# A change to a kernel

A Trainium2 kernel in Tile. Each change is traced through the code before it is run; then its result is given, and at the end why.

## The reference

~~~python
import jax
import jax.numpy as jnp
from jax import lax
import numpy as np
D_MODEL = 1024
BATCH = 1
SEQ = 512
DEPTH = 1
GRID_W = 64
HEAD_DIM = 64
NA_HEADS = 8
NA_WIN_H = 8
NA_WIN_W = 16
GQA_HEADS = 8
GQA_KV_HEADS = 2
Q_BLOCK = 128
ROPE_THETA = 10000.0
PEER_HEADS = 8
PEER_NKEYS = 128
PEER_EXPERTS = PEER_NKEYS * PEER_NKEYS
PEER_QDIM = 256
PEER_HALF = PEER_QDIM // 2
PEER_TOPK = 16
PEER_CHUNK = 128
EPS = 1e-6
NA_WIDTH = NA_HEADS * HEAD_DIM
GQA_Q_WIDTH = GQA_HEADS * HEAD_DIM
GQA_KV_WIDTH = GQA_KV_HEADS * HEAD_DIM
IN_SPLITS = (NA_WIDTH, NA_WIDTH, NA_WIDTH, GQA_Q_WIDTH, GQA_KV_WIDTH, GQA_KV_WIDTH, D_MODEL, D_MODEL)
IN_WIDTH = sum(IN_SPLITS)
IN_SPLIT_POINTS = tuple(int(p) for p in np.cumsum(IN_SPLITS)[:-1])
kernel_name = "hybrid_natten_gqa_peer_encoder"
def rmsnorm(x, g):
    xf = x.astype(jnp.float32)
    y = xf * lax.rsqrt(jnp.mean(xf * xf, axis=-1, keepdims=True) + EPS)
    return (y * g.astype(jnp.float32)).astype(x.dtype)
def neighbourhood_attention(q, k, v, rpb):
    b, s, h, dh = q.shape
    rows = s // GRID_W
    kh = min(NA_WIN_H, rows)
    q = q.reshape(b, rows, GRID_W, h, dh)
    k = k.reshape(b, rows, GRID_W, h, dh)
    v = v.reshape(b, rows, GRID_W, h, dh)
    r = jnp.arange(rows)
    row_start = jnp.clip(r - kh // 2, 0, rows - kh)
    key_rows = row_start[:, None] + jnp.arange(kh)[None, :]
    k_g = k[:, key_rows]
    v_g = v[:, key_rows]
    c = jnp.arange(GRID_W)
    col_start = jnp.clip(c - NA_WIN_W // 2, 0, GRID_W - NA_WIN_W)
    in_win = (c[None, :] >= col_start[:, None]) & (c[None, :] < col_start[:, None] + NA_WIN_W)
    dr = key_rows - r[:, None] + (NA_WIN_H - 1)
    dc = jnp.clip(c[None, :] - c[:, None], -(NA_WIN_W - 1), NA_WIN_W - 1) + (NA_WIN_W - 1)
    bias = rpb[:, dr[:, None, :, None], dc[None, :, None, :]].astype(jnp.float32)
    scores = jnp.einsum("brqhd,brkwhd->bhrqkw", q, k_g).astype(jnp.float32) * (dh ** -0.5) + bias[None]
    scores = jnp.where(in_win[:, None, :], scores, -jnp.inf)
    probs = jax.nn.softmax(scores.reshape(b, h, rows, GRID_W, kh * GRID_W), axis=-1)
    probs = probs.reshape(b, h, rows, GRID_W, kh, GRID_W).astype(v.dtype)
    out = jnp.einsum("bhrqkw,brkwhd->brqhd", probs, v_g)
    return out.reshape(b, s, h * dh)
def _rotate(x, ang):
    half = x.shape[-1] // 2
    x1, x2 = x[..., :half], x[..., half:]
    cos = jnp.cos(ang)[None, :, None, :]
    sin = jnp.sin(ang)[None, :, None, :]
    return jnp.concatenate([x1 * cos - x2 * sin, x2 * cos + x1 * sin], axis=-1)
def axial_rope(x):
    b, s, h, dh = x.shape
    sec = dh // 2
    nf = sec // 2
    t = jnp.arange(s)
    inv = ROPE_THETA ** (-jnp.arange(nf, dtype=jnp.float32) / nf)
    ang_r = (t // GRID_W).astype(jnp.float32)[:, None] * inv[None, :]
    ang_c = (t % GRID_W).astype(jnp.float32)[:, None] * inv[None, :]
    xf = x.astype(jnp.float32)
    out = jnp.concatenate([_rotate(xf[..., :sec], ang_r), _rotate(xf[..., sec:], ang_c)], axis=-1)
    return out.astype(x.dtype)
def gqa_attention(q, k, v):
    b, s, h, dh = q.shape
    hkv = k.shape[2]
    grp = h // hkv
    nblk = s // Q_BLOCK
    qb = q.reshape(b, nblk, Q_BLOCK, hkv, grp, dh).transpose(1, 0, 2, 3, 4, 5)
    scale = dh ** -0.5
    def block(qblk):
        sc = jnp.einsum("bqngd,bknd->bngqk", qblk, k).astype(jnp.float32) * scale
        p = jax.nn.softmax(sc, axis=-1).astype(v.dtype)
        return jnp.einsum("bngqk,bknd->bqngd", p, v)
    out = lax.map(block, qb)
    return out.transpose(1, 0, 2, 3, 4, 5).reshape(b, s, h * dh)
def peer(xn, w_q, sub_keys, u, v):
    b, s, d = xn.shape
    t = b * s
    xt = xn.reshape(t, d)
    q = (xt @ w_q).reshape(t, PEER_HEADS, 2, PEER_HALF)
    sc = jnp.einsum("thpc,hpnc->thpn", q, sub_keys).astype(jnp.float32)
    top_s, top_i = lax.top_k(sc, PEER_TOPK)
    cand_s = (top_s[:, :, 0, :, None] + top_s[:, :, 1, None, :]).reshape(t, PEER_HEADS, PEER_TOPK * PEER_TOPK)
    cand_i = (top_i[:, :, 0, :, None] * PEER_NKEYS + top_i[:, :, 1, None, :]).reshape(t, PEER_HEADS, PEER_TOPK * PEER_TOPK)
    best_s, best_pos = lax.top_k(cand_s, PEER_TOPK)
    idx = jnp.take_along_axis(cand_i, best_pos, axis=-1)
    gate = jax.nn.softmax(best_s, axis=-1)
    nchunk = t // PEER_CHUNK
    x_c = xt.reshape(nchunk, PEER_CHUNK, d)
    i_c = idx.reshape(nchunk, PEER_CHUNK, PEER_HEADS * PEER_TOPK)
    g_c = gate.reshape(nchunk, PEER_CHUNK, PEER_HEADS * PEER_TOPK)
    def chunk(args):
        xc, ic, gc = args
        uc = u[ic]
        act = jnp.einsum("cd,ced->ce", xc, uc).astype(jnp.float32)
        hid = (jax.nn.gelu(act, approximate=False) * gc).astype(xc.dtype)
        return jnp.einsum("ce,ced->cd", hid, v[ic])
    out = lax.map(chunk, (x_c, i_c, g_c))
    return out.reshape(b, s, d)
def setup_inputs(seed: int = 0) -> dict:
    key = jax.random.key(seed)
    ks = jax.random.split(key, 16)
    f32 = jnp.float32
    nrm = lambda k, shape, scale: jax.random.normal(k, shape, f32) * scale
    return {
        "x": nrm(ks[0], (BATCH, SEQ, D_MODEL), 1.0),
        "norm1_g": 1.0 + nrm(ks[1], (DEPTH, D_MODEL), 0.1),
        "w_in": nrm(ks[2], (DEPTH, D_MODEL, IN_WIDTH), D_MODEL ** -0.5),
        "na_rpb": nrm(ks[3], (DEPTH, NA_HEADS, 2 * NA_WIN_H - 1, 2 * NA_WIN_W - 1), 0.5),
        "gqa_q_norm_g": 1.0 + nrm(ks[4], (DEPTH, HEAD_DIM), 0.1),
        "gqa_k_norm_g": 1.0 + nrm(ks[5], (DEPTH, HEAD_DIM), 0.1),
        "w_proj_a": nrm(ks[6], (DEPTH, NA_WIDTH, D_MODEL), NA_WIDTH ** -0.5),
        "w_proj_b": nrm(ks[7], (DEPTH, GQA_Q_WIDTH, D_MODEL), GQA_Q_WIDTH ** -0.5),
        "w_out": nrm(ks[8], (DEPTH, D_MODEL, D_MODEL), D_MODEL ** -0.5),
        "norm2_g": 1.0 + nrm(ks[9], (DEPTH, D_MODEL), 0.1),
        "peer_w_q": nrm(ks[10], (DEPTH, D_MODEL, PEER_HEADS * PEER_QDIM), D_MODEL ** -0.5),
        "peer_sub_keys": nrm(ks[11], (DEPTH, PEER_HEADS, 2, PEER_NKEYS, PEER_HALF), PEER_HALF ** -0.5),
        "peer_u": nrm(ks[12], (DEPTH, PEER_EXPERTS, D_MODEL), D_MODEL ** -0.5),
        "peer_v": nrm(ks[13], (DEPTH, PEER_EXPERTS, D_MODEL), PEER_HEADS ** -0.5),
        "norm_f_g": 1.0 + nrm(ks[14], (D_MODEL,), 0.1),
    }
def reference(x, norm1_g, w_in, na_rpb, gqa_q_norm_g, gqa_k_norm_g, w_proj_a, w_proj_b, w_out,
              norm2_g, peer_w_q, peer_sub_keys, peer_u, peer_v, norm_f_g):
    b, s, _ = x.shape
    for l in range(DEPTH):
        h = rmsnorm(x, norm1_g[l])
        proj = h @ w_in[l]
        qa, ka, va, qb, kb, vb, ga, gb = jnp.split(proj, IN_SPLIT_POINTS, axis=-1)
        ya = neighbourhood_attention(
            qa.reshape(b, s, NA_HEADS, HEAD_DIM),
            ka.reshape(b, s, NA_HEADS, HEAD_DIM),
            va.reshape(b, s, NA_HEADS, HEAD_DIM),
            na_rpb[l])
        qh = axial_rope(rmsnorm(qb.reshape(b, s, GQA_HEADS, HEAD_DIM), gqa_q_norm_g[l]))
        kh = axial_rope(rmsnorm(kb.reshape(b, s, GQA_KV_HEADS, HEAD_DIM), gqa_k_norm_g[l]))
        yb = gqa_attention(qh, kh, vb.reshape(b, s, GQA_KV_HEADS, HEAD_DIM))
        merged = jax.nn.sigmoid(ga) * (ya @ w_proj_a[l]) + jax.nn.sigmoid(gb) * (yb @ w_proj_b[l])
        x = x + merged @ w_out[l]
        x = x + peer(rmsnorm(x, norm2_g[l]), peer_w_q[l], peer_sub_keys[l], peer_u[l], peer_v[l])
    return rmsnorm(x, norm_f_g)
_drawn_inputs = setup_inputs
def setup_inputs(seed=0):
    import zlib
    import numpy as np
    out = dict(_drawn_inputs(seed))
    spreads = {}
    factors = {'gqa_q_norm_g': 4.656, 'gqa_k_norm_g': 4.395}
    for name, (base, spread) in spreads.items():
        noise = np.random.default_rng([zlib.crc32(name.encode()), seed]).standard_normal(out[name].shape)
        drawn = base * np.exp(spread * noise) if base else spread * noise
        out[name] = jnp.asarray(drawn.astype(out[name].dtype))
    for name, factor in factors.items():
        out[name] = (out[name] * factor).astype(out[name].dtype)
    return out
~~~

## The kernel

This version passes the check below. Parts that the changes do not touch are left out, as marked.

~~~python
from contextlib import ExitStack
import numpy as np
import concourse.bass as bass
import concourse.bacc as bacc
import concourse.tile as tile
from concourse import mybir
from concourse.masks import make_identity
from concourse._compat import with_exitstack
F32 = mybir.dt.float32
F32R = mybir.dt.float32r
I32 = mybir.dt.int32
U32 = mybir.dt.uint32
# ... lines 13 to 15 left out
AX = mybir.AxisListType
PSUM = bass.MemoryType.PSUM
DRAM = bass.MemoryType.DRAM
P = 128
S = 512
D = 1024
NT = 4
KD = 8
H = 8
DH = 64
NK = 128
TOPK = 16
EPS = 1e-6
# ... lines 29 to 36 stand in the diff
CAND = ((0, 16), (16, 8), (24, 5), (29, 4), (33, 3))
NCAND = 50
@with_exitstack
def tile_block(ctx, tc, x, out, g1, g2, gfr, gq, gk, w_in, w_a, w_b, w_o, w_q,
               rpb, keys, u_rows, u_blk, v_blk, rope_c, rope_s, mask, iota):
# ... lines 42 to 44 left out
    vec = nc.vector
    pool = nc.gpsimd
    const = ctx.enter_context(tc.tile_pool(name="const", bufs=1))
    wp = ctx.enter_context(tc.tile_pool(name="wp", bufs=4))
    xp = ctx.enter_context(tc.tile_pool(name="xp", bufs=1))
# ... lines 50 to 70 stand in the diff
        act(hi, src, AF.Copy, scale=scale)
        if isinstance(scale, float) and scale == 1.0:
            vec.tensor_tensor(out=lo, in0=src, in1=hi.bitcast(F32), op=ALU.subtract)
        else:
            vec.scalar_tensor_tensor(out=lo, in0=src, scalar=scale, in1=hi.bitcast(F32),
                                     op0=ALU.mult, op1=ALU.subtract)
    def acc3(ps, pairs, pin=False):
# ... lines 78 to 84 left out
    def rstd_of(ss, n, width, p, dst=None):
        m = p.tile([P, n], F32, name="ms")
        vec.tensor_scalar(out=m, in0=ss, scalar1=1.0 / width, scalar2=EPS, op0=ALU.mult, op1=ALU.add)
        r = p.tile([P, n], F32, name="rstd") if dst is None else dst
        t = p.tile([P, n], F32, name="rt")
        act(r, m, AF.Sqrt)
        vec.reciprocal(out=r, in_=r)
        vec.tensor_tensor(out=t, in0=r, in1=r, op=ALU.mult)
        vec.tensor_tensor(out=t, in0=t, in1=m, op=ALU.mult)
        vec.tensor_scalar(out=t, in0=t, scalar1=-0.5, scalar2=1.5, op0=ALU.mult, op1=ALU.add)
        vec.tensor_tensor(out=r, in0=r, in1=t, op=ALU.mult)
        return r
    dp = ctx.enter_context(tc.tile_pool(name="dp", bufs=1, space=DRAM))
    bdram = dp.tile([H, P, 512], F32, name="bdram")
    gdram = dp.tile([P, TD // CH, P * CH], F32, name="gdram")
    def rstd_int(ss, shape, width, p, tag):
        m = p.tile(shape, F32, name="rm" + tag)
        vec.tensor_scalar(out=m, in0=ss, scalar1=1.0 / width, scalar2=EPS, op0=ALU.mult, op1=ALU.add)
        r = p.tile(shape, F32, name="rr" + tag)
        t = p.tile(shape, F32, name="rt" + tag)
        vec.tensor_copy(out=t, in_=m.bitcast(I32))
        vec.tensor_scalar(out=r.bitcast(I32), in0=t, scalar1=-0.5, scalar2=1597463007.0,
                          op0=ALU.mult, op1=ALU.add)
        vec.tensor_scalar(out=m, in0=m, scalar1=-0.5, scalar2=None, op0=ALU.mult)
        for _ in range(4):
            vec.tensor_tensor(out=t, in0=r, in1=r, op=ALU.mult)
            vec.tensor_tensor(out=t, in0=t, in1=m, op=ALU.mult)
            vec.scalar_tensor_tensor(out=r, in0=t, scalar=1.5, in1=r, op0=ALU.add, op1=ALU.mult)
        return r
    x_t = xp.tile([P, NT, D], F32, name="x_t")
    nc.sync.dma_start(x_t[:, 0], x[0:P])
# ... lines 116 to 128 stand in the diff
            for k in range(4):
                nc.tensor.transpose(ps[:, k * P:(k + 1) * P],
                                    src[:, (kk * 4 + k) * P:(kk * 4 + k + 1) * P], ident)
            sl = (slice(None), slice(kk * 4, kk * 4 + 4), slice(tt * P, (tt + 1) * P))
            split(xh[sl], xl[sl], ps.rearrange("p (k t) -> p k t", k=4))
    def proj_T(piece, eng=pool):
        hi, lo = load_split(piece, eng)
        ps = psm.tile([P, S], F32, name="ps_mm")
# ... lines 137 to 144 stand in the diff
            for k in range(KD):
                hi, lo = pieces[k // 4]
                sl = slice((k % 4) * 256, (k % 4 + 1) * 256)
                lh, ll = lhs(k, tt)
# ... lines 149 to 154 stand in the diff
    with ExitStack() as pa:
# ... lines 156 to 199 stand in the diff
            g5 = g.rearrange("p (s h f) -> p s h f", s=2, h=2)
            for hf in range(2):
                for sec in range(2):
                    o = sec * 32 + hf * 16
# ... lines 204 to 217 left out
        def stack_T(stk, dst, tt):
            ps = psa.tile([P, S], F32, name="ps_t")
            for j in range(4):
                nc.tensor.transpose(ps[:, j * P:(j + 1) * P], stk[:, j].bitcast(F32), ident)
            for j in range(4):
# ... lines 223 to 281 stand in the diff
                lhs = qs[h % 4][:, qt * P:(qt + 1) * P]
                mm(ps, lhs, kkh[kv], start=True, stop=False)
                mm(ps, lhs, kkl[kv], start=False, stop=True)
                nm = sm.tile([P, 1], F32, name="nm")
# ... lines 286 to 292 stand in the diff
                vec.reciprocal(out=ri, in_=sm_)
                vec.tensor_scalar(out=pr_, in0=pr_, scalar1=ri, scalar2=None, op0=ALU.mult)
                pt = psa.tile([P, S], F32, name="ps_t")
                for kt in range(NT):
                    nc.tensor.transpose(pt[:, kt * P:(kt + 1) * P], pr_[:, kt * P:(kt + 1) * P], ident)
                split(pth[:, :, q2 * P:(q2 + 1) * P], ptl[:, :, q2 * P:(q2 + 1) * P],
                      pt.rearrange("p (k q) -> p k q", k=NT))
            po = psa.tile([P, S], F32, name="ps_o")
            for kt in range(NT):
# ... lines 302 to 318 stand in the diff
                    pool.tensor_tensor(
                        out=bias[:, hh, kd].rearrange("p (r c) -> p r c", r=8),
                        in0=bv[:, :, off:off + 32],
                        in1=msk[:, kd].rearrange("p (r c) -> p r c", r=8), op=ALU.add)
# ... lines 323 to 341 left out
            for qt in range(NT):
                ws = WSTART[qt]
                ps = psa.tile([P, S], F32, name="ps_s")
                for hh in range(2):
                    lhs = qS[hh][:, qt * P:(qt + 1) * P]
# ... lines 347 to 353 stand in the diff
                    vec.tensor_tensor_reduce(
                        out=sb[:, hh * 256:(hh + 1) * 256].rearrange("p (c r) -> p c r", r=8),
                        in0=ps[:, hh * 256:(hh + 1) * 256].rearrange("p (c r) -> p c r", r=8),
                        in1=bias[:, hh, KIND[qt]].rearrange("p (r c) -> p c r", r=8),
                        scale=1.0, scalar=-3.0e38, op0=ALU.add, op1=ALU.max,
                        accum_out=mx[:, hh:hh + 1])
                vec.tensor_scalar(out=nm, in0=mx, scalar1=-1.0, scalar2=None, op0=ALU.mult)
                for hh in range(2):
                    act(sb[:, hh * 256:(hh + 1) * 256], sb[:, hh * 256:(hh + 1) * 256], AF.Exp,
                        bias=nm[:, hh:hh + 1], accum_out=sums[:, qt, hh:hh + 1])
# ... lines 364 to 370 stand in the diff
                    vec.tensor_copy(out=pts, in_=pt)
                for hh in range(2):
                    for kt in range(2):
# ... lines 374 to 377 left out
                        else:
                            v = vs[:, qt - 1 + kt]
                        hc = (2 * c + hh) * DH
                        mm(po[:, qt * P + hh * DH:qt * P + (hh + 1) * DH],
                           pts[:, (hh * 2 + kt) * P:(hh * 2 + kt + 1) * P], v[:, hc:hc + DH],
# ... lines 383 to 389 stand in the diff
            for tt in range(NT):
# ... lines 391 to 443 stand in the diff
                               wt[1][:, base + k * P:base + (k + 1) * P], y[k][0], y[k][1])
                              for k in range(4)])
# ... lines 446 to 454 stand in the diff
                return mer[k][0][:, tt * P:(tt + 1) * P], mer[k][1][:, tt * P:(tt + 1) * P]
            def emit_x(tt, ps, blk=blk):
                xs = x_t[:, tt, blk * 256:(blk + 1) * 256]
# ... lines 458 to 464 stand in the diff
            r = rstd_of(st, 1, D, sm, rs3 if tt == ND else None)
            xn = pm.tile([P, D], F32, name="xn")
# ... lines 467 to 473 stand in the diff
    codeV = gp.tile([P, P], I32, name="codeV")
    gateG = gp.tile([P, P], F32, name="gateG")
    gelu_bl = []
    def layer1(j, keep, eng, pin=False):
        uh, ul = load_split(u_blk[j], eng)
        ps = psm.tile([P, S], F32, name="ps_mm")
        acc3(ps[:, :TD], [(uh[:, k * P:(k + 1) * P], ul[:, k * P:(k + 1) * P],
                           xh[:, k, :TD], xl[:, k, :TD]) for k in range(KD)], pin)
# ... lines 482 to 493 stand in the diff
        vec.tensor_copy(out=iox, in_=iota_t[:, :NCAND].unsqueeze(2).broadcast_to([P, NCAND, TOPK]))
        def topk(vals, idx, src, w):
            vec.max(out=vals[:, 0:8], in_=src)
            vec.max_index(out=idx[:, 0:8], in_max=vals[:, 0:8], in_values=src)
# ... lines 498 to 512 left out
        def scores(h):
# ... lines 514 to 522 left out
            for t2 in range(2):
                ps = psb.tile([P, S], F32, name="ps_s", bufs=4)
                for z in range(4):
                    tt, half = t2 * 2 + z // 2, z % 2
# ... lines 527 to 531 left out
        def select(sc, n, bvs, cds):
# ... lines 533 to 550 left out
            for z in range(n):
                eq = sp.tile([P, NCAND, TOPK], BF16, name="eq")
                vec.tensor_tensor(out=eq, in0=iox, in1=bf[:, z].unsqueeze(1).broadcast_to([P, NCAND, TOPK]),
                                  op=ALU.is_equal)
                eqc = sp.tile([P, NCAND, TOPK], F32, name="eqc")
                pool.tensor_tensor(out=eqc, in0=eq,
# ... lines 557 to 579 stand in the diff
                if nbl[0] < NB:
                    gelu_bl.append(layer1(nbl[0], blp, eng, pin))
                    nbl[0] += 1
        for h in range(H):
            sc = scores(h)
            select(sc, NT, lambda z: bv[:, z, h], lambda z: codes[:, z, h])
# ... lines 586 to 613 stand in the diff
                t = ch * CH + t4 * 4
                pk = ijg[t // P]
                c = t % P
                oi = stp.tile([P, 4, P], F32, name="oh_i")
                oj = stp.tile([P, 4, P], F32, name="oh_j")
                bc = lambda z: ijb[t // P][:, z, c:c + 4]
# ... lines 620 to 632 stand in the diff
                    bj = stp.tile([P, P, 4], BF16, name="bh_j")
                    vec.tensor_tensor(out=bj, in0=io4, in1=bc(1).unsqueeze(1).broadcast_to([P, P, 4]),
                                      op=ALU.is_equal)
                    act(oj, bj.rearrange("p i t -> p t i"), AF.Copy)
                ps = psb.tile([P, S], F32, name="ps_s", bufs=4)
                for z in range(4):
                    mm(ps[:, z * P:(z + 1) * P], oi[:, z], oj[:, z], start=True, stop=True)
# ... lines 640 to 658 stand in the diff
    yg = gp.tile([P, D], F32, name="yg")
# ... lines 660 to 670 stand in the diff
        hh = dq.tile([P, TD], F32R, name="hh")
        hl = dq.tile([P, TD], F32R, name="hl")
# ... lines 673 to 679 stand in the diff
            for st_, mv in ((hh, vh), (hh, vl), (hl, vh)):
                for hf in range(2):
                    mm(accs[tt][hf], st_[:, ts_], mv[:, hf * S:(hf + 1) * S],
                       start=j == 0 and st_ is hh and mv is vh,
# ... lines 684 to 686 left out
    def gather_u(p):
# ... lines 688 to 692 left out
        vec.scalar_tensor_tensor(out=jk, in0=t, scalar=1.0, in1=xg, op0=ALU.mult, op1=ALU.mult,
                                 accum_out=actg[:, p:p + 1])
# ... lines 695 to 699 left out
        vec.scalar_tensor_tensor(out=yg, in0=t, scalar=hidg[:, p:p + 1], in1=yg, op0=ALU.mult, op1=ALU.add)
    def act_g(b):
        sl = slice(b * 16, (b + 1) * 16)
        act(hidg[:, sl], actg[:, sl], AF.Gelu)
        vec.tensor_tensor(out=hidg[:, sl], in0=hidg[:, sl], in1=gateG[:, sl], op=ALU.mult)
# ... lines 705 to 723 left out
                pv += 1
    while pv < P:
# ... lines 726 to 747 stand in the diff
    inv = (np.float32(10000.0) ** (-np.arange(16, dtype=np.float32) / np.float32(16))).astype(np.float32)
    ar = r.astype(np.float32)[:, None] * inv[None]
# ... lines 750 to 753 left out
    mask = np.zeros((P, 3, 8, 32), np.float32)
    for kd, qt in ((0, 1), (1, 0), (2, 3)):
        qc = qt * 16 + np.arange(P) // 8
        kc = WSTART[qt] // 8 + np.arange(32)
        st = np.clip(qc - 8, 0, 48)
# ... lines 759 to 768 left out
def _arrays(x, norm1_g, w_in, na_rpb, gqa_q_norm_g, gqa_k_norm_g, w_proj_a, w_proj_b, w_out,
# ... lines 770 to 778 left out
    qa, ka, va, qb, kb, vb, ga, gb = np.split(w, np.cumsum([512, 512, 512, 512, 128, 128, 1024])[:], axis=1)
# ... lines 780 to 782 left out
    for nm, w in (("w_a", w_proj_a), ("w_b", w_proj_b)):
# ... lines 784 to 786 left out
    rp = np.asarray(na_rpb)[0]
# ... lines 788 to 812 left out
~~~

## The check

Each version is built for the chip and then run in the instruction-level simulator with its race detector on. The run must end, and the outputs must be finite and agree with the reference within bounds. A version can fail by a data race, a semaphore race, a deadlock, NaN or inf, wrong values, a read of memory that it has not written, or a refusal by the build. The simulator fills memory that was never written with NaN and refuses most reads of bytes that still belong to an earlier tile. Tile gives a tile its slot at its first write; tiles of one tag take their slots in the order in which the code first writes them, while other ready work may be reordered; a deadlock over slots is found when the kernel is built.

## Change 1, to the kernel above

~~~diff
--- before.py
+++ after.py
@@ -29,8 +29,7 @@
 ND = 3
 TD = ND * P
 NB = 22
-NE = 5
-CH = 16
+CH = 32
 NEG = -1.0e30
 WSTART = (0, 64, 192, 256)
 KIND = (1, 0, 0, 2)
@@ -50,21 +49,22 @@
     psm = ctx.enter_context(tc.tile_pool(name="psm", bufs=2, space=PSUM))
     ident = const.tile([P, P], F32, name="ident")
     make_identity(nc, ident)
+    warm = const.tile([P, 1], F32, name="warm")
+    vec.memset(warm, 1.0)
+    act(warm, warm, AF.Sqrt)
     iota_t = const.tile([P, P], F32, name="iota_t")
     gbuf = const.tile([P, D], F32, name="gbuf")
     def bcast(v, n):
         return bass.AP(tensor=v.tensor, offset=v.offset, ap=[[0, P], [1, n]])
-    wm = [None]
-    def load_split(src, eng=pool, tag=None):
-        raw = wp.tile([P, D], F32, name="raw", bufs=3)
+    def load_split(src, eng=pool, rawp=None):
+        if rawp is None:
+            raw = wp.tile([P, D], F32, name="raw", bufs=3)
+        else:
+            raw = rawp.tile([P, D], F32, name="raw2")
         nc.sync.dma_start(raw, src)
-        if tag:
-            hi = wm[0].tile([P, D], F32R, name="mhi")
-            lo = wm[0].tile([P, D], F32R, name="mlo")
-        else:
-            hi = wp.tile([P, D], F32R, name="whi")
-            lo = wp.tile([P, D], F32R, name="wlo")
+        hi = wp.tile([P, D], F32R, name="whi")
         act(hi, raw, AF.Copy)
+        lo = wp.tile([P, D], F32R, name="wlo")
         eng.tensor_tensor(out=lo, in0=raw, in1=hi.bitcast(F32), op=ALU.subtract)
         return hi, lo
     def split(hi, lo, src, scale=1.0):
@@ -116,13 +116,14 @@
     nc.scalar.dma_start(gbuf, bcast(g1, D))
     for tt in range(1, NT):
         nc.sync.dma_start(x_t[:, tt], x[tt * P:(tt + 1) * P])
+    xh = xp.tile([P, KD, S], F32R, name="xh")
+    xl = xp.tile([P, KD, S], F32R, name="xl")
+    kv_w = [load_split(w_in[28], vec), load_split(w_in[29], pool)]
     nc.sync.dma_start(iota_t, iota)
     for cq in range(16):
-        pool.dma_start(out=bdram[:, cq * 8:(cq + 1) * 8, :496],
-                       in_=bass.AP(tensor=rpb.tensor, offset=rpb.offset + 1 + cq,
-                                   ap=[[960, H], [64, 8], [1, 496]]))
-    xh = xp.tile([P, KD, S], F32R, name="xh")
-    xl = xp.tile([P, KD, S], F32R, name="xl")
+        nc.sync.dma_start(out=bdram[:, cq * 8:(cq + 1) * 8, :496],
+                          in_=bass.AP(tensor=rpb.tensor, offset=rpb.offset + 1 + cq,
+                                      ap=[[960, H], [64, 8], [1, 496]]))
     def to_T(src, tt, pst):
         for kk in range(2):
             ps = pst.tile([P, S], F32, name="ps_t")
@@ -137,8 +138,7 @@
         acc3(ps, [(hi[:, k * P:(k + 1) * P], lo[:, k * P:(k + 1) * P], xh[:, k], xl[:, k])
                   for k in range(KD)])
         return ps
-    def proj_N(piece0, piece1, lhs, emit, engs=(pool, pool)):
-        pieces = [load_split(piece0, engs[0]), load_split(piece1, engs[1])]
+    def proj_N(pieces, lhs, emit):
         for tt in range(NT):
             ps = psm.tile([P, S], F32, name="ps_mm")
             pairs = []
@@ -149,6 +149,8 @@
                 pairs.append((lh, ll, hi[:, sl], lo[:, sl]))
             acc3(ps[:, :256], pairs)
             emit(tt, ps[:, :256])
+    def pair(w, i):
+        return [load_split(w[i], vec), load_split(w[i + 1], pool)]
     def x_lhs(k, tt):
         return xh[:, k, tt * P:(tt + 1) * P], xl[:, k, tt * P:(tt + 1) * P]
     rs3 = const.tile([P, 1], F32, name="rs3")
@@ -156,44 +158,39 @@
         psa = pa.enter_context(tc.tile_pool(name="psa", bufs=2, space=PSUM))
         sm = pa.enter_context(tc.tile_pool(name="sm", bufs=4))
         yv = x_t.rearrange("p a (b s) -> p (a b) s", b=2)
-        ep = pa.enter_context(tc.tile_pool(name="ep", bufs=NE))
-        sq0 = wp.tile([P, D], F32, name="raw", bufs=3)
+        junk = wp.tile([P, D], F32, name="raw", bufs=3)
         for tt in range(NT):
             ss = sm.tile([P, 1], F32, name="ss1")
-            act(sq0, x_t[:, tt], AF.Square, accum_out=ss)
+            act(junk, x_t[:, tt], AF.Square, accum_out=ss)
             rs = rstd_of(ss, 1, D, sm)
             vec.scalar_tensor_tensor(out=x_t[:, tt], in0=x_t[:, tt], scalar=rs, in1=gbuf,
                                      op0=ALU.mult, op1=ALU.mult)
             to_T(x_t[:, tt], tt, psa)
         nc.sync.dma_start(gbuf, bcast(g2, D))
-        pt_ = pa.enter_context(ExitStack())
-        c2 = pt_.enter_context(tc.tile_pool(name="c2", bufs=15))
-        vap = pt_.enter_context(tc.tile_pool(name="vap", bufs=1))
-        rp = pt_.enter_context(tc.tile_pool(name="rp", bufs=1))
-        pw = pt_.enter_context(tc.tile_pool(name="pw", bufs=2))
-        def t2k(dt):
-            t = c2.tile([P, S], F32, name="c2t")
-            return t.bitcast(dt) if dt != F32 else t
-        va = vap.tile([P, NT, S], F32, name="va")
-        vs = vap.tile([P, NT - 1, S], F32, name="vs")
-        vb = vap.tile([P, NT, 2, P], F32R, name="vb")
-        msk = vap.tile([P, 3, 256], F32, name="msk")
-        nc.sync.dma_start(msk, mask)
-        kkh = [t2k(F32R) for _ in range(2)]
-        kkl = [t2k(F32R) for _ in range(2)]
-        trig = pw.tile([P, S], F32, name="prob", bufs=3)
+        pg_ = pa.enter_context(ExitStack())
+        gqp = pg_.enter_context(tc.tile_pool(name="gqp", bufs=1, side="right"))
+        pn_ = pa.enter_context(ExitStack())
+        nap = pn_.enter_context(tc.tile_pool(name="nap", bufs=1))
+        vb = gqp.tile([P, NT, 2, P], F32R, name="vb")
+        kkh = [gqp.tile([P, S], F32R, name="kkh%d" % i) for i in range(2)]
+        kkl = [gqp.tile([P, S], F32R, name="kkl%d" % i) for i in range(2)]
+        va = nap.tile([P, NT, S], F32, name="va")
+        vs = nap.tile([P, NT - 1, S], F32, name="vs")
+        msk = nap.tile([P, 3, 256], F32, name="msk")
+        trig = gqp.tile([P, S], F32, name="prob", bufs=3)
         cs = trig[:, :256].rearrange("p (t d) -> p t d", t=NT)
         sn = trig[:, 256:].rearrange("p (t d) -> p t d", t=NT)
         nc.sync.dma_start(cs, rope_c)
         nc.sync.dma_start(sn, rope_s)
-        gqt = rp.tile([P, DH], F32, name="gqt")
+        gqt = gqp.tile([P, DH], F32, name="gqt")
         nc.sync.dma_start(gqt, bcast(gq, DH))
-        gkt = rp.tile([P, DH], F32, name="gkt")
+        gkt = gqp.tile([P, DH], F32, name="gkt")
         nc.sync.dma_start(gkt, bcast(gk, DH))
+        nc.sync.dma_start(msk, mask)
         tab = {}
         for nm, g, sc in (("q", gqt, 0.125), ("k", gkt, 1.0)):
-            gc = rp.tile([P, NT, DH], F32, name="gc_" + nm)
-            gs = rp.tile([P, NT, DH], F32, name="gs_" + nm)
+            gc = gqp.tile([P, NT, DH], F32, name="gc_" + nm)
+            gs = gqp.tile([P, NT, DH], F32, name="gs_" + nm)
             vec.scalar_tensor_tensor(out=gc, in0=cs, scalar=sc,
                                      in1=g.unsqueeze(1).broadcast_to([P, NT, DH]),
                                      op0=ALU.mult, op1=ALU.mult)
@@ -223,59 +220,59 @@
                 act(dst[j][:, tt * P:(tt + 1) * P], ps[:, j * P:(j + 1) * P], AF.Copy)
         h3 = lambda t, n: t.rearrange("p (h d) -> p h d", h=n)
         ssk = sm.tile([P, NT, 2], F32, name="ssk")
-        kraw = pw.tile([P, S], F32, name="npt")
+        kraw = gqp.tile([P, NT, 256], F32R, name="pth", bufs=2).bitcast(F32).rearrange("p k q -> p (k q)")[:, :S]
         def emit_kv(tt, ps):
-            sq = rp.tile([P, 256], F32, name="t2")
+            sq = gqp.tile([P, 256], F32, name="t2")
             act(kraw[:, tt * P:(tt + 1) * P], ps[:, :P], AF.Copy)
             vec.tensor_tensor(out=sq[:, :P], in0=kraw[:, tt * P:(tt + 1) * P],
                               in1=kraw[:, tt * P:(tt + 1) * P], op=ALU.mult)
             vec.tensor_reduce(out=ssk[:, tt], in_=h3(sq[:, :P], 2), axis=AX.X, op=ALU.add)
             split(vb[:, tt, :, :DH], vb[:, tt, :, DH:], h3(ps[:, P:], 2))
-        proj_N(w_in[28], w_in[29], x_lhs, emit_kv, (vec, pool))
+        proj_N(kv_w, x_lhs, emit_kv)
         def finish_k():
             rk = rstd_int(ssk, [P, NT, 2], DH, sm, "k")
             k8 = h3(kraw, NT * 2)
             vec.tensor_tensor(out=k8, in0=k8, in1=rk.rearrange("p t h -> p (t h)").unsqueeze(2).broadcast_to([P, NT * 2, DH]),
                               op=ALU.mult)
             for tt in range(NT):
-                t1 = rp.tile([P, 256], F32, name="t1")
-                t2 = rp.tile([P, 256], F32, name="t2")
+                t1 = gqp.tile([P, 256], F32, name="t1")
+                t2 = gqp.tile([P, 256], F32, name="t2")
                 kr = h3(t1[:, :P], 2)
                 rope(kr, h3(t2[:, :P], 2), k8[:, tt * 2:tt * 2 + 2], 2, tab["k"][0][:, tt], tab["k"][1][:, tt])
-                kst = rp.tile([P, 4, 2, DH], F32R, name="qst")
+                kst = gqp.tile([P, 4, 2, DH], F32R, name="qst")
                 for z in range(2):
                     act(kst[:, 0:2, z], kr, AF.Copy)
                     vec.tensor_tensor(out=kst[:, 2:4, z], in0=kr, in1=kst[:, 0:2, 0].bitcast(F32),
                                       op=ALU.subtract)
                 stack_T(kst.rearrange("p a b d -> p a (b d)"), kkh + kkl, tt)
         def q_block(blk):
-            qs = [t2k(F32R) for _ in range(4)]
+            qs = [gqp.tile([P, S], F32R, name="qs", bufs=7) for _ in range(4)]
             ssq = sm.tile([P, NT, 4], F32, name="ssq")
             def emit_q(tt, ps):
-                sq = rp.tile([P, 256], F32, name="t2")
+                sq = gqp.tile([P, 256], F32, name="t2")
                 act(sq, ps, AF.Square)
                 vec.tensor_reduce(out=ssq[:, tt], in_=h3(sq, 4), axis=AX.X, op=ALU.add)
-                t1 = rp.tile([P, 256], F32, name="t1")
-                t2 = rp.tile([P, 256], F32, name="t2")
+                t1 = gqp.tile([P, 256], F32, name="t1")
+                t2 = gqp.tile([P, 256], F32, name="t2")
                 qr = h3(t1, 4)
                 rope(qr, h3(t2, 4), h3(ps, 4), 4, tab["q"][0][:, tt], tab["q"][1][:, tt])
-                qst = rp.tile([P, 4, 2, DH], F32R, name="qst")
+                qst = gqp.tile([P, 4, 2, DH], F32R, name="qst")
                 split(qst[:, :, 0], qst[:, :, 1], qr)
                 stack_T(qst.rearrange("p a b d -> p a (b d)"), qs, tt)
-            proj_N(w_in[24 + 2 * blk], w_in[25 + 2 * blk], x_lhs, emit_q, (vec, pool))
+            proj_N(pair(w_in, 24 + 2 * blk), x_lhs, emit_q)
             return qs, rstd_int(ssq, [P, NT, 4], DH, sm, "q")
         def v_block(blk):
             def emit_va(tt, ps):
                 act(va[:, tt, blk * 256:(blk + 1) * 256], ps, AF.Copy)
-            proj_N(w_in[30 + 2 * blk], w_in[31 + 2 * blk], x_lhs, emit_va, (vec, pool))
+            proj_N(pair(w_in, 30 + 2 * blk), x_lhs, emit_va)
         def v_shift():
             for s in range(NT - 1):
                 nc.sync.dma_start(vs[0:64, s], va[64:128, s])
                 nc.sync.dma_start(vs[64:128, s], va[0:64, s + 1])
         def gqa(qs, rq, h, half, yT):
             kv = h // 4
-            pth = pw.tile([P, NT, 256], F32R, name="pth")
-            ptl = pw.tile([P, NT, 256], F32R, name="ptl")
+            pth = gqp.tile([P, NT, 256], F32R, name="pth", bufs=2)
+            ptl = gqp.tile([P, NT, 256], F32R, name="ptl", bufs=2)
             for q2 in range(2):
                 qt = half * 2 + q2
                 ps = psa.tile([P, S], F32, name="ps_s")
@@ -286,7 +283,7 @@
                 rqs = rq[:, qt, h % 4:h % 4 + 1]
                 vec.tensor_reduce(out=nm, in_=ps, axis=AX.X, op=ALU.max, negate=True)
                 vec.tensor_tensor(out=nm, in0=nm, in1=rqs, op=ALU.mult)
-                pr_ = pw.tile([P, S], F32, name="prob", bufs=3)
+                pr_ = gqp.tile([P, S], F32, name="prob", bufs=3)
                 sm_ = sm.tile([P, 1], F32, name="sums")
                 act(pr_, ps, AF.Exp, bias=nm, scale=rqs, accum_out=sm_)
                 ri = sm.tile([P, 1], F32, name="ri")
@@ -302,17 +299,17 @@
                 mm(po[:, :256], vb[:, kt, kv], pth[:, kt], start=kt == 0, stop=False)
                 mm(po[:, :256], vb[:, kt, kv], ptl[:, kt], start=False, stop=kt == NT - 1)
             a = (h % 2) * 64
-            tmp = pw.tile([P, 256], F32, name="otmp")
+            tmp = gqp.tile([P, 256], F32, name="otmp", bufs=2)
             act(tmp[a:a + 64], po[64 - a:128 - a, :256], AF.Copy)
             vec.tensor_tensor(out=yT[a:a + 64, half * 256:(half + 1) * 256],
                               in0=po[a:a + 64, :256], in1=tmp[a:a + 64], op=ALU.add)
         def natten(c):
-            qS = [t2k(F32R) for _ in range(2)]
-            kh = [t2k(F32R) for _ in range(2)]
-            kl = [t2k(F32R) for _ in range(2)]
-            bias = pw.tile([P, 2, 3, 256], F32, name="bias", bufs=1)
+            qS = [nap.tile([P, S], F32R, name="nqk", bufs=8) for _ in range(2)]
+            kh = [nap.tile([P, S], F32R, name="nqk", bufs=8) for _ in range(2)]
+            kl = [nap.tile([P, S], F32R, name="nqk", bufs=8) for _ in range(2)]
+            bias = nap.tile([P, 2, 3, 256], F32, name="bias", bufs=1)
             for hh in range(2):
-                braw = pw.tile([P, 8, 48], F32, name="braw", bufs=1)
+                braw = nap.tile([P, 8, 48], F32, name="braw", bufs=1)
                 nc.sync.dma_start(braw, bdram[2 * c + hh].rearrange("q (r c) -> q r c", r=8)[:, :, :48])
                 bv = braw[:, ::-1, ::-1]
                 for kd, off in ((0, 8), (1, 16), (2, 0)):
@@ -347,7 +344,7 @@
                     o = ps[:, hh * 256:(hh + 1) * 256]
                     mm(o, lhs, kh[hh][:, ws:ws + 256], start=True, stop=False)
                     mm(o, lhs, kl[hh][:, ws:ws + 256], start=False, stop=True)
-                sb = pw.tile([P, S], F32, name="prob", bufs=3)
+                sb = gqp.tile([P, S], F32, name="prob", bufs=3)
                 mx = sm.tile([P, 2], F32, name="nmx")
                 nm = sm.tile([P, 2], F32, name="nnm")
                 for hh in range(2):
@@ -364,7 +361,7 @@
                 pt = psa.tile([P, S], F32, name="ps_t")
                 for j in range(4):
                     nc.tensor.transpose(pt[:, j * P:(j + 1) * P], sb[:, j * P:(j + 1) * P], ident)
-                pts = pw.tile([P, S], F32, name="npt")
+                pts = nap.tile([P, S], F32, name="npt", bufs=2)
                 if qt % 2:
                     act(pts, pt, AF.Copy)
                 else:
@@ -383,7 +380,7 @@
                            start=kt == 0, stop=kt == 1)
             ri = sm.tile([P, NT, 2], F32, name="nri")
             vec.reciprocal(out=ri, in_=sums)
-            yn = pw.tile([P, NT, 2, DH], F32, name="yn", bufs=1)
+            yn = nap.tile([P, NT, 2, DH], F32, name="yn", bufs=1)
             vec.tensor_tensor(out=yn, in0=po.rearrange("p (t h d) -> p t h d", t=NT, h=2),
                               in1=ri.unsqueeze(3).broadcast_to([P, NT, 2, DH]), op=ALU.mult)
             pt = psa.tile([P, S], F32, name="ps_t")
@@ -391,53 +388,53 @@
                 nc.tensor.transpose(pt[:, tt * P:(tt + 1) * P],
                                     yn[:, tt].rearrange("p h d -> p (h d)"), ident)
             act(yv[:, c], pt, AF.Copy)
+        for blk in range(2):
+            v_block(blk)
+        v_shift()
+        natten(0)
+        finish_k()
+        natten(1)
+        qr0 = q_block(0)
+        natten(2)
+        natten(3)
+        pn_.close()
+        ys = pa.enter_context(tc.tile_pool(name="ys", bufs=8, reuse_waits="tile"))
+        ep = pa.enter_context(tc.tile_pool(name="ep", bufs=16, reuse_waits="tile"))
         gate_e = {}
         def gate_proj(gi, c):
             ps = proj_T(w_in[8 + gi * 8 + c])
             e = ep.tile([P, S], F32, name="esig")
             act(e, ps, AF.Copy)
             gate_e[gi, c] = e
-        qs, rq = q_block(0)
-        finish_k()
-        for blk in range(2):
-            v_block(blk)
-        v_shift()
-        for c in range(4):
-            natten(c)
-            if c == 2:
-                qs, rq = q_block(1)
-            for h in (2 * c, 2 * c + 1):
-                for half in range(2):
-                    gqa(qs, rq, h, half, yv[:, 4 + c])
-        for z in range(NE):
-            gate_proj(z % 2, z // 2)
-        pt_.close()
-        c3 = pa.enter_context(tc.tile_pool(name="c3", bufs=32))
-        pm = pa.enter_context(tc.tile_pool(name="pm", bufs=2))
-        wm[0] = pa.enter_context(tc.tile_pool(name="wm", bufs=3))
-        def hilo():
-            hi = c3.tile([P, S], F32R, name="c3t")
-            lo = c3.tile([P, S], F32R, name="c3t")
+        def hilo(p, src):
+            hi = p.tile([P, S], F32R, name="c3t")
+            lo = p.tile([P, S], F32R, name="c3t")
+            split(hi, lo, src)
             return hi, lo
-        ya, yb = [], []
-        for c in range(8):
-            hi, lo = hilo()
-            split(hi, lo, yv[:, c])
-            (ya if c < 4 else yb).append((hi, lo))
+        ya = [hilo(ys, yv[:, c]) for c in range(4)]
+        for h in range(8):
+            if h == 2:
+                qr1 = q_block(1)
+            for half in range(2):
+                gqa(*(qr0 if h < 4 else qr1), h, half, yv[:, 4 + h // 2])
+            gate_proj(0, h)
+            gate_proj(1, h)
+        pg_.close()
+        c3 = pa.enter_context(tc.tile_pool(name="c3", bufs=24, reuse_waits="tile"))
+        pm = pa.enter_context(tc.tile_pool(name="pm", bufs=2, reuse_waits="tile"))
+        yb = [hilo(c3, yv[:, 4 + c]) for c in range(4)]
         for tt in range(NT):
             nc.sync.dma_start(x_t[:, tt], x[tt * P:(tt + 1) * P])
         mer = []
         for c2_ in range(4):
-            wa = load_split(w_a[c2_], pool, "m")
-            wb = load_split(w_b[c2_], pool, "m")
+            wa = load_split(w_a[c2_], vec)
+            wb = load_split(w_b[c2_], pool)
             for cc in range(2):
                 c = c2_ * 2 + cc
                 m = []
                 for gi, (wt, y) in enumerate(((wa, ya), (wb, yb))):
-                    if (gi, c) not in gate_e:
-                        gate_proj(gi, c)
                     e = gate_e[gi, c]
-                    act(e, e, AF.Sigmoid)
+                    tc.keep_in_program_order(act(e, e, AF.Sigmoid))
                     pp = psa.tile([P, S], F32, name="ps_o")
                     base = cc * 512
                     acc3(pp, [(wt[0][:, base + k * P:base + (k + 1) * P],
@@ -446,9 +443,7 @@
                     vec.tensor_tensor(out=e, in0=e, in1=pp, op=ALU.mult)
                     m.append(e)
                 vec.tensor_tensor(out=m[0], in0=m[0], in1=m[1], op=ALU.add)
-                hi, lo = hilo()
-                split(hi, lo, m[0])
-                mer.append((hi, lo))
+                mer.append(hilo(c3, m[0]))
         ss2 = sm.tile([P, NT, 4], F32, name="ss2")
         for blk in range(4):
             def m_lhs(k, tt):
@@ -458,7 +453,7 @@
                 vec.tensor_tensor(out=xs, in0=xs, in1=ps, op=ALU.add)
                 sq = pm.tile([P, 256], F32, name="otmp", bufs=1)
                 act(sq, xs, AF.Square, accum_out=ss2[:, tt, blk:blk + 1])
-            proj_N(w_o[2 * blk], w_o[2 * blk + 1], m_lhs, emit_x, (vec, pool))
+            proj_N(pair(w_o, 2 * blk), m_lhs, emit_x)
         for tt in range(NT):
             st = sm.tile([P, 1], F32, name="ss1")
             vec.tensor_reduce(out=st, in_=ss2[:, tt], axis=AX.X, op=ALU.add)
@@ -467,7 +462,7 @@
             vec.scalar_tensor_tensor(out=xn, in0=x_t[:, tt], scalar=r, in1=gbuf,
                                      op0=ALU.mult, op1=ALU.mult)
             to_T(xn, tt, psa)
-    gp = ctx.enter_context(tc.tile_pool(name="gp", bufs=1))
+    gp = ctx.enter_context(tc.tile_pool(name="gp", bufs=1, reuse_waits="tile"))
     xg = gp.tile([P, D], F32, name="xg")
     vec.scalar_tensor_tensor(out=xg, in0=x_t[:, ND], scalar=rs3, in1=gbuf, op0=ALU.mult, op1=ALU.mult)
     codeU = gp.tile([P, P], I32, name="codeU")
@@ -482,12 +477,12 @@
         ge = keep.tile([P, TD], F32, name="ge")
         act(ge, ps[:, :TD], AF.Gelu)
         return ge
-    blp = ctx.enter_context(tc.tile_pool(name="blp", bufs=NB))
+    blp = ctx.enter_context(tc.tile_pool(name="blp", bufs=NB, reuse_waits="tile"))
     with ExitStack() as pb:
-        psb = pb.enter_context(tc.tile_pool(name="psb", bufs=2, space=PSUM))
-        s1p = pb.enter_context(tc.tile_pool(name="s1p", bufs=1))
+        psb = pb.enter_context(tc.tile_pool(name="psb", bufs=2, space=PSUM, reuse_waits="tile"))
+        s1p = pb.enter_context(tc.tile_pool(name="s1p", bufs=1, reuse_waits="tile"))
         pq = pb.enter_context(ExitStack())
-        sp = pq.enter_context(tc.tile_pool(name="sp", bufs=2))
+        sp = pq.enter_context(tc.tile_pool(name="sp", bufs=2, reuse_waits="tile"))
         bv = s1p.tile([P, NT, H, TOPK], F32, name="bv")
         codes = s1p.tile([P, NT, H, TOPK], F32, name="codes")
         iox = s1p.tile([P, NCAND, TOPK], BF16, name="iox")
@@ -557,23 +552,6 @@
                                    in1=ccode[:, z].unsqueeze(2).broadcast_to([P, NCAND, TOPK]),
                                    op=ALU.mult)
                 vec.tensor_reduce(out=cds(z), in_=eqc.rearrange("p n k -> p k n"), axis=AX.X, op=ALU.add)
-        def gates(tt, dst):
-            g = dst.rearrange("p (h k) -> p h k", h=H)
-            vec.tensor_tensor(out=g, in0=bv[:, tt], in1=bv[:, tt, :, 0:1].broadcast_to([P, H, TOPK]),
-                              op=ALU.subtract)
-            act(dst, dst, AF.Exp)
-            s = s1p.tile([P, H], F32, name="gsum", bufs=2)
-            vec.tensor_reduce(out=s, in_=g, axis=AX.X, op=ALU.add)
-            vec.reciprocal(out=s, in_=s)
-            vec.tensor_tensor(out=g, in0=g, in1=s.unsqueeze(2).broadcast_to([P, H, TOPK]), op=ALU.mult)
-        def codes_of(tt):
-            ci = s1p.tile([P, P], I32, name="ci", bufs=1)
-            vec.tensor_copy(out=ci, in_=codes[:, tt].rearrange("p h k -> p (h k)"))
-            ii = s1p.tile([P, P], I32, name="ii", bufs=1)
-            vec.tensor_scalar(out=ii, in0=ci, scalar1=7, scalar2=None, op0=ALU.logical_shift_right)
-            jj = s1p.tile([P, P], I32, name="jj", bufs=1)
-            vec.tensor_scalar(out=jj, in0=ci, scalar1=127, scalar2=None, op0=ALU.bitwise_and)
-            return ci, ii, jj
         nbl = [0]
         def backlog(n, eng=vec, pin=False):
             for _ in range(n):
@@ -586,28 +564,44 @@
             if h:
                 backlog(1, pool)
         backlog(5, pool)
-        pq.close()
+        gt = s1p.tile([P, NT, P], F32, name="gt")
+        g4 = gt.rearrange("p t (h k) -> p (t h) k", k=TOPK)
+        b4 = bv.rearrange("p t h k -> p (t h) k")
+        vec.tensor_tensor(out=g4, in0=b4, in1=b4[:, :, 0:1].broadcast_to([P, NT * H, TOPK]), op=ALU.subtract)
+        act(gt, gt, AF.Exp)
+        gsum = sp.tile([P, NT * H], F32, name="gsum", bufs=1)
+        vec.tensor_reduce(out=gsum, in_=g4, axis=AX.X, op=ALU.add)
+        vec.reciprocal(out=gsum, in_=gsum)
+        vec.tensor_tensor(out=g4, in0=g4, in1=gsum.unsqueeze(2).broadcast_to([P, NT * H, TOPK]), op=ALU.mult)
+        ci = sp.tile([P, NT, P], I32, name="ci", bufs=1)
+        ii = sp.tile([P, NT, P], I32, name="ii", bufs=1)
+        jj = sp.tile([P, NT, P], I32, name="jj", bufs=1)
+        fi = sp.tile([P, ND, P], F32, name="fi", bufs=1)
+        fj = sp.tile([P, ND, P], F32, name="fj", bufs=1)
+        vec.tensor_copy(out=ci, in_=codes.rearrange("p t h k -> p t (h k)"))
+        vec.tensor_scalar(out=ii, in0=ci, scalar1=7, scalar2=None, op0=ALU.logical_shift_right)
+        vec.tensor_scalar(out=jj, in0=ci, scalar1=127, scalar2=None, op0=ALU.bitwise_and)
+        vec.tensor_copy(out=fi, in_=ii[:, :ND])
+        vec.tensor_copy(out=fj, in_=jj[:, :ND])
         ijg, ijb = [], []
-        io4 = s1p.tile([P, P, 4], BF16, name="io4")
-        vec.tensor_copy(out=io4, in_=iota_t.unsqueeze(2).broadcast_to([P, P, 4]))
         for tt in range(ND):
-            gt = s1p.tile([P, P], F32, name="gt", bufs=2)
-            gates(tt, gt)
-            ci, ii, jj = codes_of(tt)
-            fi = s1p.tile([P, P], F32, name="fi", bufs=1)
-            vec.tensor_copy(out=fi, in_=ii)
-            fj = s1p.tile([P, P], F32, name="fj", bufs=1)
-            vec.tensor_copy(out=fj, in_=jj)
             ps = psb.tile([P, S], F32, name="ps_t")
-            for z, src in enumerate((fi, fj, gt)):
+            for z, src in enumerate((fi[:, tt], fj[:, tt], gt[:, tt])):
                 nc.tensor.transpose(ps[:, z * P:(z + 1) * P], src, ident)
+            pb_ = s1p.tile([P, 2, P], BF16, name="pkb", bufs=3)
+            vec.tensor_copy(out=pb_, in_=ps[:, :2 * P].rearrange("p (z t) -> p z t", z=2))
+            ijb.append(pb_)
             pk = s1p.tile([P, P], F32, name="pk", bufs=3)
             vec.tensor_copy(out=pk, in_=ps[:, 2 * P:3 * P])
             ijg.append(pk)
-            pb_ = s1p.tile([P, 2, P], BF16, name="pkb", bufs=3)
-            vec.tensor_copy(out=pb_, in_=ps[:, :2 * P].rearrange("p (z t) -> p z t", z=2))
-            ijb.append(pb_)
-        stp = pb.enter_context(tc.tile_pool(name="stp", bufs=3))
+        vec.tensor_copy(out=codeU, in_=ci[:, ND])
+        vec.tensor_copy(out=gateG, in_=gt[:, ND])
+        vec.tensor_scalar(out=jj[:, ND], in0=jj[:, ND], scalar1=7, scalar2=None, op0=ALU.logical_shift_left)
+        vec.tensor_tensor(out=codeV, in0=ii[:, ND], in1=jj[:, ND], op=ALU.add)
+        pq.close()
+        io4 = s1p.tile([P, P, 4], BF16, name="io4")
+        vec.tensor_copy(out=io4, in_=iota_t.unsqueeze(2).broadcast_to([P, P, 4]))
+        stp = pb.enter_context(tc.tile_pool(name="stp", bufs=3, reuse_waits="tile"))
         for ch in range(TD // CH):
             stg = stp.tile([P, P, CH], F32, name="stg", bufs=2)
             for t4 in range(CH // 4):
@@ -620,13 +614,13 @@
                 bi = stp.tile([P, P, 4], BF16, name="bh_i")
                 vec.tensor_tensor(out=bi, in0=io4, in1=bc(0).unsqueeze(1).broadcast_to([P, P, 4]),
                                   op=ALU.is_equal)
-                if t4 % 4 == 3:
+                if t4 == 7:
                     for z in range(4):
                         act(oi[:, z], bi[:, :, z], AF.Copy, scale=pk[:, c + z:c + z + 1])
                 else:
                     pool.tensor_tensor(out=oi, in0=bi.rearrange("p i t -> p t i"),
                                        in1=pk[:, c:c + 4].unsqueeze(2).broadcast_to([P, 4, P]), op=ALU.mult)
-                if t4 % 2:
+                if t4 % 3:
                     vec.tensor_tensor(out=oj, in0=iota_t.unsqueeze(1).broadcast_to([P, 4, P]),
                                       in1=bc(1).unsqueeze(2).broadcast_to([P, 4, P]), op=ALU.is_equal)
                 else:
@@ -640,19 +634,14 @@
                 act(stg[:, :, t4 * 4:t4 * 4 + 4].rearrange("p j t -> p t j"),
                     ps.rearrange("p (t j) -> p t j", t=4), AF.Copy)
             nc.sync.dma_start(gdram[:, ch], stg.rearrange("p j t -> p (j t)"))
-            if ch % 4 == 3:
+            if ch % 2:
                 backlog(1)
-        gates(ND, gateG)
-        ci, ii, jj = codes_of(ND)
-        vec.tensor_copy(out=codeU, in_=ci)
-        vec.tensor_scalar(out=jj, in0=jj, scalar1=7, scalar2=None, op0=ALU.logical_shift_left)
-        vec.tensor_tensor(out=codeV, in0=ii, in1=jj, op=ALU.add)
         backlog(NB, vec, True)
-    psd = ctx.enter_context(tc.tile_pool(name="psd", bufs=1, space=PSUM))
+    psd = ctx.enter_context(tc.tile_pool(name="psd", bufs=1, space=PSUM, reuse_waits="tile"))
     pd = ctx.enter_context(ExitStack())
-    gq_ = pd.enter_context(tc.tile_pool(name="gq_", bufs=2))
-    dq = pd.enter_context(tc.tile_pool(name="dq", bufs=2))
-    gat = pd.enter_context(tc.tile_pool(name="gat", bufs=3))
+    gq_ = pd.enter_context(tc.tile_pool(name="gq_", bufs=2, reuse_waits="tile"))
+    dq = pd.enter_context(tc.tile_pool(name="dq", bufs=2, reuse_waits="tile"))
+    gat = pd.enter_context(tc.tile_pool(name="gat", bufs=3, reuse_waits="tile"))
     accs = [[psd.tile([P, S], F32, name="acc%d%d" % (tt, hf)) for hf in range(2)] for tt in range(ND)]
     actg = gp.tile([P, P], F32, name="actg")
     hidg = gp.tile([P, P], F32, name="hidg")
@@ -660,11 +649,11 @@
     vec.tensor_copy(out=yg, in_=x_t[:, ND])
     gtile = [None]
     def hidden(j, ge):
-        if j % 8 == 0:
-            g = gq_.tile([P, TD // CH, 8 * CH], F32, name="gtl")
-            nc.sync.dma_start(g, gdram[:, :, j * CH:(j + 8) * CH])
+        if j % 4 == 0:
+            g = gq_.tile([P, TD // CH, 4 * CH], F32, name="gtl", bufs=3)
+            nc.sync.dma_start(g, gdram[:, :, j * CH:(j + 4) * CH])
             gtile[0] = g
-        gj = gtile[0][:, :, (j % 8) * CH:(j % 8 + 1) * CH]
+        gj = gtile[0][:, :, (j % 4) * CH:(j % 4 + 1) * CH]
         hd = dq.tile([P, TD], F32, name="hd")
         vec.tensor_tensor(out=hd.rearrange("p (c t) -> p c t", t=CH),
                           in0=ge.rearrange("p (c t) -> p c t", t=CH), in1=gj, op=ALU.mult)
@@ -673,7 +662,7 @@
         split(hh, hl, hd)
         return hh, hl
     def layer2(j, hid):
-        vh, vl = load_split(v_blk[j])
+        vh, vl = load_split(v_blk[j], pool, dq)
         hh, hl = hid
         for tt in range(ND):
             ts_ = slice(tt * P, (tt + 1) * P)
@@ -726,22 +715,25 @@
         gather_v(pv)
         pv += 1
     pd.close()
-    fin = ctx.enter_context(tc.tile_pool(name="fin", bufs=2))
+    fin = ctx.enter_context(tc.tile_pool(name="fin", bufs=3, reuse_waits="tile"))
     nc.sync.dma_start(gbuf, bcast(gfr, D))
-    for tt in range(NT):
-        if tt < ND:
-            y = fin.tile([P, D], F32, name="fy")
-            for hf in range(2):
-                vec.tensor_tensor(out=y[:, hf * S:(hf + 1) * S], in0=x_t[:, tt, hf * S:(hf + 1) * S],
-                                  in1=accs[tt][hf], op=ALU.add)
-        else:
-            y = yg
-        o = fin.tile([P, D], F32, name="fo")
-        s = fin.tile([P, 1], F32, name="fs")
-        act(o, y, AF.Square, accum_out=s)
-        r = rstd_of(s, 1, D, fin)
-        vec.scalar_tensor_tensor(out=o, in0=y, scalar=r, in1=gbuf, op0=ALU.mult, op1=ALU.mult)
-        nc.sync.dma_start(out[tt * P:(tt + 1) * P], o)
+    for tt in (3, 0, 1, 2):
+        y = yg if tt == ND else fin.tile([P, D], F32, name="fy")
+        o = fin.tile([P, D], F32, name="fo", bufs=4)
+        s = fin.tile([P, 2], F32, name="fs")
+        st = fin.tile([P, 1], F32, name="ft")
+        for hf in range(2):
+            sl = slice(hf * S, (hf + 1) * S)
+            if tt < ND:
+                vec.tensor_tensor(out=y[:, sl], in0=x_t[:, tt, sl], in1=accs[tt][hf], op=ALU.add)
+            act(o[:, sl], y[:, sl], AF.Square, accum_out=s[:, hf:hf + 1])
+        vec.tensor_tensor(out=st, in0=s[:, 0:1], in1=s[:, 1:2], op=ALU.add)
+        r = rstd_of(st, 1, D, fin)
+        for hf in range(2):
+            sl = slice(hf * S, (hf + 1) * S)
+            vec.scalar_tensor_tensor(out=o[:, sl], in0=y[:, sl], scalar=r, in1=gbuf[:, sl],
+                                     op0=ALU.mult, op1=ALU.mult)
+            nc.sync.dma_start(out[tt * P:(tt + 1) * P, sl], o[:, sl])
 def _consts():
     t = np.arange(S)
     r, c = t % 8, t // 8
~~~

### Trace

1. The diff, hunk by hunk.
 - Constants: NE goes, CH becomes 32.
 - Head: tile `warm` and a Sqrt on it; `load_split` takes `rawp` (tag raw2) and loses the `wm` path.
 - `kv_w` is loaded early; the bdram DMAs move to nc.sync.
 - `proj_N` takes loaded pieces; `pair` is new.
 - Pools c2, vap, rp, pw become gqp (side right) and nap; tags qs (7), nqk (8), pth/ptl (2); kraw sits in a pth slot.
 - The attention order changes; ys (8), ep (16), c3 (24), pm follow, with `reuse_waits="tile"`.
 - The PEER gates and codes are batched over NT; ci, ii, jj, fi, fj live in sp.
 - stg, gdram and gtl take new shapes; layer2 stages through dq; the final loop runs in halves, order 3, 0, 1, 2.

2. Names. Is `act` bound before `act(warm, warm, AF.Sqrt)`? Printed lines 45 to 77 never define it although `split` uses it, so its binding lies in lines 42-44 or at module level, above the new line. `vec.memset(warm, 1.0)` writes warm before the Sqrt reads it. Printed uses of t2k, pw, rp, c2, vap, `wm` and NE are all replaced; the left-out lines are unseen.

3. Early weights. kv_w takes raw slots 0 and 1, and `junk` takes the third of 3. whi and wlo have 4 slots, and kv_w holds two until `proj_N(kv_w, ...)`, the first projection. The next pair takes slots 2 and 3, and the pair after waits for kv matmuls that stand earlier in the code. No cycle forms. xh and xl are now allocated before the loads, but first written in to_T.

4. bdram on nc.sync. Both sides are DRAM and F32, so no cast is involved; the Trainium skill ties cast and accumulate to GpSimd but leaves plain copies free. The first dim is 8 on each side, and each DMA has 64 runs, far under 65,535. Queue order does not order the later read `nc.sync.dma_start(braw, bdram[...])`; bdram is a tile of pool dp, so its write and read carry a tracked dependency with a semaphore.

5. Space in the attention phase, bytes per partition. const 5184, wp 12288+16384+16384=45056, xp 49152: 99392.
 gqp: vb 4096, kk 8192, prob 6144, gqt+gkt 512, tables 4096, t1+t2 2048, qst 2048, qs 14336, pth+ptl 16384, otmp 2048 = 59904.
 nap: va 8192, vs 6144, msk 3072, nqk 16384, bias 6144, braw 1536, npt 4096, yn 2048 = 47616.
 Together 107520. The old pools: c2 30720, vap 21504, rp 8704, pw 38400, ep 10240 = 109568. The new set is 2048 smaller, warm adds only 32, and sm is unchanged.
 After pn_ closes: ys 16384 + ep 32768 = 49152, with gqp 109056, still 512 below the old set; with warm's 32 it stays below.
 After pg_ closes: c3 49152, pm 1024+8192, with ys and ep 107520. It fits.

6. Pool nesting. pg_ is entered first, then pn_; `pn_.close()` comes before ys and ep open on the left. gqp is on the right, so `pg_.close()` below live left pools does not break the left stack. c3 and pm then open above ep. This holds.

7. Slot counts. qs: q_block(0) takes 4 of 7. At h=2, q_block(1) takes three free ones, and its fourth needs qs0[0], whose last readers are gqa h=0, halves 0 and 1, already emitted. Head h=3 still reads qs0[3], untouched. h=4..7 read qr1.
 nqk: natten(0) takes 6 of 8; natten(1) takes 2 free and four of natten(0)'s, whose readers precede.
 pth: kraw holds one slot until finish_k, which precedes the first gqa. kraw is written per tt over columns 0..511 by emit_kv before k8 reads it.
 prob: trig holds one of 3, read only in the table build; natten needs one at a time.
 ep: 16 esig tiles for 16 gate_proj calls. ys: 4 pairs = 8. c3: yb 8 + mer 16 = 24. No tag runs out.

8. Order of values. v_block(0), v_block(1) and v_shift precede natten(0), so va and vs are full. finish_k needs kraw, ssk and tab["k"], all earlier; kkh and kkl are written there, before any gqa. yv aliases x_t; every to_T on x_t precedes the first `act(yv[:, c], pt, ...)`, and the reload of x_t follows the ya and yb splits. gate_proj reads xh and xl, which change only at the second norm. All gate_e keys (0..1, 0..7) exist before the merge. These are tracked tile accesses.

9. PSUM: psm 2 + psa 3 tags × 2 = 8 banks; psb 2+4 with psm 8; psd 6+2 = 8. Counts are unchanged. The verdict does not assume a fault in `reuse_waits`.

10. Gates. `gt` "p t (h k) -> p (t h) k" has strides 128 and 16, which merge to a 16-element step; bv merges likewise. gsum is [P, 32] and matches. fi and fj copy only :ND, then jj[:, ND] is shifted in place. codeU, codeV and gateG take slice ND, written before `pq.close()`. The integer conversions stay below 2^24. Values equal the old per-tt ones.

11. Is the CH change consistent? TD//CH = 12. stg [P, 128, 32] flattens to 4096 = P*CH, gdram's last dim. For ch=0, t4=0..7 covers tokens 0..31; ch=3 covers 96..127, t//P = 0; ch=4 starts at 128, c=0; ch=11 ends at 383. No group crosses 128. The read at j=0 takes columns 0:128 and at j=124 3968:4096; gtl is [P, 12, 128]; gj is [P, 12, 32] against ge's (c t), t=32. The t4==7 and t4%3 arms choose engines only. Backlog: 7+5, then six in the loop (odd ch), then the rest to 22.

12. gp 10752, blp 33792 over 99392: 143936. s1p as printed 11840, stp 18432+32768 = 51200: 206976 against about 212,800, leaving about 5,800. Left-out lines might add s1p tiles. sp gains ci, ii, jj 6144, fi, fj 3072 and gsum 128; its total cannot be formed. In the last phase gtl falls from 24576 to 18432 while raw2 adds 8192: 2048 more. fin takes 12288+16384 and smalls after pd closes.

13. layer2: raw2 has 2 slots, written by DMA and read by the Copy and subtract at once; whi and wlo stay in wp. Final loop: both halves write s[:, 0:1] and s[:, 1:2] before `vec.tensor_tensor(out=st, ...)`; o is scratch for Square, then overwritten in the same half by vec, a tracked WAW; each half is stored separately, covering all 1024 columns. yg is complete after the gather_v loop, and gbuf is reloaded after xg and xn have read it.

14. Weighing. No printed line yields a certain fault. The riskiest new access is the grown gdram staging, closed by `gj = gtile[0][:, :, (j % 4) * CH:(j % 4 + 1) * CH]` with matching 12×32 shapes; kraw's loan of a pth slot is closed by finish_k standing before the first gqa. Residual risk lies in the unseen pool contents and the per-tile reuse. The forecast is that the version should pass.

Verdict before the run: it passes the check (chance of passing: 82 in 100).

### Result

The version passed the check.

## Why change 1 passed

A near version gave wrong values:

~~~text
output 0 (1, 512, 1024): relative error 7.822e-01 (under 2e-2 is asked for); farthest at (0, 262, 374): 2.7879786491394043 for -1.8439011573791504
~~~

From that version to this one:

~~~diff
--- before.py
+++ after.py
@@ -159,7 +159,8 @@
         sm = pa.enter_context(tc.tile_pool(name="sm", bufs=4))
         yv = x_t.rearrange("p a (b s) -> p (a b) s", b=2)
+        junk = wp.tile([P, D], F32, name="raw", bufs=3)
         for tt in range(NT):
             ss = sm.tile([P, 1], F32, name="ss1")
-            act(xl[:, 2 * tt:2 * tt + 2].rearrange("p a b -> p (a b)"), x_t[:, tt], AF.Square, accum_out=ss)
+            act(junk, x_t[:, tt], AF.Square, accum_out=ss)
             rs = rstd_of(ss, 1, D, sm)
             vec.scalar_tensor_tensor(out=x_t[:, tt], in0=x_t[:, tt], scalar=rs, in1=gbuf,
@@ -220,5 +221,5 @@
         h3 = lambda t, n: t.rearrange("p (h d) -> p h d", h=n)
         ssk = sm.tile([P, NT, 2], F32, name="ssk")
-        kraw = gqp.tile([P, S], F32, name="prob", bufs=3)
+        kraw = gqp.tile([P, NT, 256], F32R, name="pth", bufs=2).bitcast(F32).rearrange("p k q -> p (k q)")[:, :S]
         def emit_kv(tt, ps):
             sq = gqp.tile([P, 256], F32, name="t2")
~~~

The easiest place to break was the scratch output of the first norm's Square. Only `accum_out=ss` matters there, so the elementwise result needs memory whose old contents no later reader needs. Here `junk = wp.tile([P, D], F32, name="raw", bufs=3)` supplies it. It is the third raw slot beside the two of `kv_w`, and no instruction reads it.

The near version wrote the squares into `xl[:, 2 * tt:2 * tt + 2]`, all 512 token columns of two k slices. Yet `to_T(x_t[:, tt], tt, psa)` fills all 8 k slices of xl, for the 128 columns of its own tt. So the Square of tt=1 overwrites k 2,3 of columns 0:128. That of tt=2 overwrites k 4,5 of columns 0:256, and that of tt=3 k 6,7 of columns 0:384. Nothing writes those low parts again before the projections read them.

The accesses are ordered, so the message reports finite wrong values, 7.822e-01, and no race. The kernel orders its tokens by column (`r, c = t % 8, t // 8`), so row 262 of the output, grid row 4 and column 6, is kernel token 52 if the left-out host code undoes that order. That token lies in tile 0, whose k 2 to 7 were spoiled by tt=1, 2 and 3; attention then spreads the error. The other differing line only moves kraw from a prob slot to a pth slot, a separate tracked tile either way. The cause is read from the code, as neither edit was run alone (not run). The rule, from the code: scratch output must not land in live operand bytes.

The trace in hindsight. The forecast was right. The recounted sums hold: 107520 and 109568 bytes in attention, 206976 of about 212,800 later. Step 3 placed `junk` in the third raw slot, which is the deciding fact, but took it only as a slot count and never asked which bytes the Square overwrites. Step 8 came near with xh and xl. Step 14 named the gdram staging as the riskiest access instead. Steps 2 and 12 leaned on left-out lines (the binding of `act`, the full contents of s1p and sp), and step 9 on `reuse_waits`. The pass settles for the build and simulator that the name is bound, the pools fit and the reuse is ordered in this kernel; it settles nothing about the chip.

To carry over. When an activation is kept only for its `accum_out`, check in a loop that its elementwise output covers no slice that an earlier trip has already filled and a later reader needs; ordering alone does not protect such bytes.
